# A change to a kernel

A Trainium2 kernel in Tile. Each change is traced through the code before it is run; then its result is given, and at the end why.

## The inputs

From the reference program:

~~~python
D_MODEL = 1024
BATCH = 1
SEQ = 512
DEPTH = 1
HG_WIDTH = D_MODEL // 2
HG_HEAD_DIM = 128
HG_HEADS = HG_WIDTH // HG_HEAD_DIM
ML_WIDTH = D_MODEL - HG_WIDTH
ML_V_DIM = 128
ML_HEADS = ML_WIDTH // ML_V_DIM
ML_QK_DIM = ML_V_DIM // 2
D_MIX = HG_WIDTH + ML_WIDTH
CONV_WIDTH = 4
D_FF = 2816
CHUNK = 64
EPS = 1e-6
SPLIT_SIZES = (HG_WIDTH, HG_WIDTH, HG_WIDTH, HG_WIDTH,
               ML_HEADS * ML_QK_DIM, ML_HEADS * ML_QK_DIM,
               ML_WIDTH, ML_WIDTH,
               ML_HEADS, ML_HEADS)
D_IN = 4 * HG_WIDTH + 2 * ML_HEADS * ML_QK_DIM + 2 * ML_WIDTH + 2 * ML_HEADS
kernel_name = "hymba_hgrn2_mlstm_macaron_sandwich"
_drawn_inputs = setup_inputs
def setup_inputs(seed: int = 0) -> dict:
    key = jax.random.key(seed)
    ks = jax.random.split(key, 16)
    nrm = jax.random.normal
    gate_bias = jnp.concatenate([
        0.1 * nrm(ks[8], (DEPTH, ML_HEADS)),
        jnp.linspace(3.0, 6.0, ML_HEADS)[None, :] + 0.1 * nrm(ks[9], (DEPTH, ML_HEADS))], axis=-1)
    return {
        "x": nrm(ks[0], (BATCH, SEQ, D_MODEL), jnp.float32),
        "norm_pre": 1.0 + 0.05 * nrm(ks[1], (DEPTH, 3, D_MODEL)),
        "norm_post": 1.0 + 0.05 * nrm(ks[2], (DEPTH, 3, D_MODEL)),
        "ffn1_w_in": nrm(ks[3], (DEPTH, D_MODEL, 2 * D_FF)) * D_MODEL ** -0.5,
        "ffn1_w_out": nrm(ks[4], (DEPTH, D_FF, D_MODEL)) * D_FF ** -0.5,
        "w_mix_in": nrm(ks[5], (DEPTH, D_MODEL, D_IN)) * D_MODEL ** -0.5,
        "conv_w": nrm(ks[6], (DEPTH, CONV_WIDTH, 2 * ML_HEADS * ML_QK_DIM)) * CONV_WIDTH ** -0.5,
        "conv_b": 0.02 * nrm(ks[7], (DEPTH, 2 * ML_HEADS * ML_QK_DIM)),
        "mlstm_gate_bias": gate_bias,
        "hgrn_lb_logits": 0.5 * nrm(ks[10], (DEPTH + 1, HG_WIDTH)),
        "hgrn_norm": 1.0 + 0.05 * nrm(ks[11], (DEPTH, HG_WIDTH)),
        "mlstm_norm": 1.0 + 0.05 * nrm(ks[12], (DEPTH, ML_WIDTH)),
        "w_mix_out": nrm(ks[13], (DEPTH, D_MIX, D_MODEL)) * D_MIX ** -0.5,
        "ffn2_w_in": nrm(ks[14], (DEPTH, D_MODEL, 2 * D_FF)) * D_MODEL ** -0.5,
        "ffn2_w_out": nrm(ks[15], (DEPTH, D_FF, D_MODEL)) * D_FF ** -0.5,
    }
def setup_inputs(seed=0):
    import zlib
    import numpy as np
    out = dict(_drawn_inputs(seed))
    spreads = {}
    factors = {'conv_b': 4.876}
    for name, (base, spread) in spreads.items():
        noise = np.random.default_rng([zlib.crc32(name.encode()), seed]).standard_normal(out[name].shape)
        drawn = base * np.exp(spread * noise) if base else spread * noise
        out[name] = __import__('jax').numpy.asarray(drawn.astype(out[name].dtype))
    for name, factor in factors.items():
        out[name] = (out[name] * factor).astype(out[name].dtype)
    return out
~~~

## The kernel

This version passes the check below. Parts that the changes do not touch are left out, as marked.

~~~python
from collections import deque
from contextlib import ExitStack, contextmanager
import concourse.bass as bass
import concourse.tile as tile
from concourse import mybir
from concourse.masks import make_identity
F32 = mybir.dt.float32
F32R = mybir.dt.float32r
AF = mybir.ActivationFunctionType
ALU = mybir.AluOpType
PSUM = bass.MemoryType.PSUM
P = 128
T = 512
D = 1024
FF = 2816
NT = T // P
ND = D // P
NF = FF // P
EPS = 1e-6
RAW, WBUF, PAD, LATE, FAR = 3, 4, 128, 112, 64
PAIRS = NF // 2
EARLY = 2
HALF = T // 2
KH = ND // 2
FILL = (15, 12, 3, 4)
NH = 4
W = 512
HQ, HF, HI, HG, MQ, MV, MO, MG = 0, 512, 1024, 1536, 2048, 2560, 3072, 3584
LEVELS = (1, 64, 32, 16, 8, 4, 2)
TINY = 1e-37
OUT = ("p0 p1 k3 p5 p6 k4 p7 p8 p10 b2 p9".split(), "r9 b2 p0 k3 p1 k4 p10 p5 p6 p7 p8".split())
I32 = mybir.dt.int32
HEAD = 3
HEADS = [("c1", 0), ("c3", 0), ("c2", 0), ("c4", 0), ("p1", 1), ("e1", 0), ("e3", 0)]
HEADS += [("e2", 0), ("p1", 2), ("p2", 1), ("e4", 0), ("p2", 2)]
ORDER = HEADS + [(p, 1) for p in ("p7", "p5", "p3", "p6")] + [("p5", 2), ("p7", 2), ("p3", 2), ("p4", 1), ("p6", 2)]
# ... lines 37 to 42 left out
    def __init__(self, key, src, a, b, ring="raw", depth=3, ahead=3, group=None):
        self.key, self.src, self.a, self.b, self.ring, self.depth, self.ahead = key, src, a, b, ring, depth, ahead
        self.group = group
class Item:
    def __init__(self, key, loads, rows=None, adds=(), dst=None, then=None, late=None, defer=False, apart=False):
        self.apart = apart
        self.key, self.loads, self.rows, self.adds, self.dst, self.then, self.late = key, loads, rows, adds, dst, then, late
        self.defer = defer
        self.reads = {key, *(k for pair in adds for k in pair)}
class Layer:
    def __init__(self, ctx, tc, aps):
# ... lines 54 to 56 left out
        pool = lambda name, **kw: ctx.enter_context(tc.tile_pool(name=name, bufs=1, **kw))
        self.cp, self.wp, self.sp, self.psp = pool("cp"), pool("wp"), pool("sp"), pool("psp", space=PSUM)
        self.dp = pool("dp", space=bass.MemoryType.DRAM)
        self.uid, self.hold, self.pend = 0, (), ()
        self.wt, self.free, self.slot = None, deque(range(WBUF)), {}
        self.ident = self.cp.tile([P, P], F32, name="ident")
        make_identity(nc, self.ident)
        self.nhalf = self.cp.tile([P, 8], F32, name="nhalf")
        nc.gpsimd.memset(self.nhalf, -0.5)
        self.xs = self.cp.tile([P, NT, D], F32, name="xs")
        x = self.xt = self.cp.tile([P, 8 * D + PAD], F32R, name="xq")
        self.at = (0, 2 * D + PAD, 4 * D + PAD, 6 * D + PAD)
        self.xq = [x[:, o : o + 2 * D].rearrange("p (b k t) -> p b k t", b=2, k=KH) for o in self.at]
        self.x0 = tuple(x[:, o : o + D].rearrange("p (k t) -> p k t", k=KH) for o in (0, D + 16))
        self.prm = self.cp.tile([P, 36], F32, name="prm")
    def name(self, s):
        self.uid += 1
        return f"{s}_{self.uid}"
    def ps(self):
        return self.psp.tile([P, 512], F32, tag="ps", bufs=8, name=self.name("ps"))
    def col(self, n=1):
        return self.sp.tile([P, n], F32, tag=f"col{n}", bufs={1: 12}.get(n, 4), name=self.name("col"))
    def gain(self, tag, row):
        g = self.cp.tile([P, D], F32, tag=tag, bufs=1, name=self.name(tag))
        self.nc.sync.dma_start(g, row.broadcast_to([P, D]))
        return g
    def gain_pe(self, tag, row):
        nc = self.nc
        g = self.cp.tile([P, D], F32, tag=tag, bufs=1, name=self.name(tag))
        r = self.hf[0:1, 14:16, :].rearrange("p a t -> p (a t)")
        nc.sync.dma_start(r, row)
        one = self.st("one", P)[:1]
        nc.gpsimd.memset(one, 1.0)
        self.spare = self.ps()
        self.spin(2)
        for h in range(2):
            ps = self.ps()
            v = slice(512 * h, 512 * h + 512)
            nc.tensor.matmul(ps, one, r[:, v], start=True, stop=True)
            nc.vector.tensor_copy(g[:, v], ps)
        return g
    def spin(self, n):
        for _ in range(n):
            self.nc.tensor.matmul(self.spare[:, :P], self.ident, self.ident, start=True, stop=True)
    def mm3(self, ps, sh, sl, mh, ml, start, stop, **kw):
        mm = self.nc.tensor.matmul
        mm(ps, sh, mh, start=start, stop=False, **kw)
        mm(ps, sh, ml, start=False, stop=False, **kw)
        mm(ps, sl, mh, start=False, stop=stop, **kw)
    def xop(self, k, part, t0, t1):
        if t1 - t0 == T:
            one, two = self.at[k // KH], self.at[2 + k // KH]
            whole = self.xt[:, one:]
            step = list(whole.ap)[0]
            return bass.AP(whole.tensor, whole.offset + part * D + k % KH * HALF, [list(step), [two - one, 2], [1, HALF]])
        q = self.xq[2 * (t0 // HALF) + k // KH]
        return q[:, part, k % KH, t0 % HALF : (t1 - 1) % HALF + 1]
# ... lines 114 to 138 left out
    def load_due(self, n):
        lds = self.due.pop(n, ())
        for ld in lds:
            pool = self.wp if ld.ring == "raw" else self.hpool
            self.raw[ld.key] = pool.tile([P, ld.a, ld.b], F32, tag=ld.ring, bufs=ld.depth, name=self.name(ld.ring))
        for ld in sorted(lds, key=lambda ld: self.first[ld.key]):
            self.load(ld)
    def start_loads(self):
        lds = self.due[-1]
        self.due[-1] = []
        load, self.load = self.load, lambda ld: None
        self.due[-1] = lds
        self.load_due(-1)
        self.load = load
        return deque(sorted(lds, key=lambda ld: self.first[ld.key]))
    def load(self, ld):
        self.nc.sync.dma_start(self.raw[ld.key], ld.src)
    def split(self):
        nc = self.nc
        it = self.items.popleft()
        raw = self.raw[it.key]
        _, a, b = raw.shape
        if it.dst:
            w = it.dst()
        else:
            if self.wt is None:
                self.wt = self.wp.tile([P, (2 * D + 128) * WBUF], F32R, name="w")
            n = self.free.popleft()
            o = PAD + (2 * D + 128) * n - 16 * (it.late if it.late is not None else b == 512)
            w = self.wt[:, o : o + 2 * D].rearrange("p (b k t) -> p b k t", b=2, k=a)
            if it.apart:
                w = tuple(self.wt[:, v : v + D].rearrange("p (k t) -> p k t", k=a) for v in (o, o + D + 16))
            self.slot[id(w)] = n, w
        hi, lo = self.both(w)
        self.ready.append((w, it.dst is not None))
        rows = it.rows
        if rows is None:
            yield from self.cast(hi, lo, raw, it.defer)
        else:
            for j in range(a):
                nc.scalar.activation(hi[:, j], raw[:, j], AF.Copy, scale=rows[:, j : j + 1])
            yield
            for j in range(a):
                nc.vector.scalar_tensor_tensor(
                    lo[:, j], raw[:, j], rows[:, j : j + 1], hi[:, j].bitcast(F32), op0=ALU.mult, op1=ALU.subtract
                )
        with self.behind(*self.hold):
            for out, other in it.adds:
                o, c = self.raw[out], self.raw[other]
                nc.gpsimd.tensor_tensor(o, o, c, op=ALU.add)
        if it.then:
            it.then(raw)
        self.load_due(self.done)
        self.done += 1
        yield
# ... lines 194 to 207 left out
    def flush(self):
        for f in self.pend:
            f()
        self.pend = ()
    def both(self, w):
        return w if isinstance(w, tuple) else (w[:, 0], w[:, 1])
    def place(self, t, a, late=False):
        o = LATE if late else 0
        return t[:, o : o + 2 * D].rearrange("p (b k t) -> p b k t", b=2, k=a)
    def feed(self, most=WBUF):
        while self.items and self.alive + sum(not own for _, own in self.ready) < most:
            for _ in self.split():
                pass
    def pull(self, feed=True):
        if feed:
            self.feed()
        w, own = self.ready.popleft()
        self.alive += not own
        return w
    def drop(self, w):
        if id(w) in self.slot:
            self.alive -= 1
            self.free.append(self.slot.pop(id(w))[0])
    def rpow(self, ss, a, b):
        nc = self.nc
        n = ss.shape[1]
        m, r = self.col(n), self.col(n)
        nc.gpsimd.tensor_scalar(m, ss, a, b, op0=ALU.mult, op1=ALU.add)
        nc.gpsimd.tensor_tensor(r, m, self.nhalf[:, :n], op=ALU.pow)
        return r
    def turn(self, src, h):
        pt = self.ps()
        for c in range(4):
            k = 4 * h + c
            self.nc.tensor.transpose(pt[:, c * P : (c + 1) * P], src[:, k * P : (k + 1) * P], self.ident)
        return pt.rearrange("p (c t) -> p c t", c=4)
    def two(self, dst, i, src):
        v = slice((i % 2) * P, (i % 2 + 1) * P)
        self.nc.scalar.copy(dst[:, 0, :, v], src)
        return self.nc.vector.tensor_tensor(dst[:, 1, :, v], src, dst[:, 0, :, v].bitcast(F32), op=ALU.subtract)
    def to_t(self, i, src, halves=(0, 1)):
        for h in halves:
            low = self.two(self.xq[2 * (i // 2) + h], i, self.turn(src, h))
        return low
    def part(self, i, h, src):
        pv = self.turn(src, h)
        v = slice(i * P, (i + 1) * P)
        hi, lo = (q[:, :, v] for q in self.left["p2" if h else "p1"])
        yield
        self.nc.scalar.copy(hi, pv)
        yield
        self.nc.vector.tensor_tensor(lo, pv, hi.bitcast(F32), op=ALU.subtract)
        yield
        self.nc.scalar.copy(self.xf[h][:, :, v], pv)
        yield
# ... lines 263 to 295 left out
    def to_s(self, i, src):
        if i < 2:
            for h in range(2):
                g = self.part(i, h, src)
                for _ in range(3):
                    next(g)
                self.copies.append(g)
        else:
            self.gs.append(self.sums(i, src))
            next(self.gs[-1])
    def junk(self):
        return self.sp.tile([P, 512], F32, tag="junk", bufs=1, name=self.name("junk"))
    def rms(self, halves, scale=1.0):
# ... lines 309 to 311 left out
        for h in range(2):
            ss, m = self.col(), self.col()
            self.square = nc.scalar.activation(self.junk(), halves[h], AF.Square, accum_out=ss)
            nc.gpsimd.tensor_scalar(m, ss, s2 / D, b, op0=ALU.mult, op1=ALU.add)
            b = m
            yield m
        r = self.col()
        self.pow = nc.gpsimd.tensor_tensor(r, b, self.nhalf[:, :1], op=ALU.pow)
        yield r
    def pre(self, i, g):
        nc = self.nc
        x = self.xs[:, i, :]
        *_, r = self.rms([x[:, :512], x[:, 512:]])
        xn = self.xn_tile(i)
        for h in range(2):
            v = slice(512 * h, 512 * h + 512)
            scaled = nc.vector.scalar_tensor_tensor(xn[:, v], x[:, v], r, g[:, v], op0=ALU.mult, op1=ALU.mult)
        self.normed = [self.square, scaled]
        return xn
    def post0(self, ps, g, scale):
        y = self.st("y")
        parts = [ps]
        rms = self.rms(parts, scale)
        self.mean = next(rms)
        self.nc.vector.tensor_tensor(y, ps, g[:, :512], op=ALU.mult)
        return y, parts, rms
    def post1(self, i, y, parts, rms, ps, g):
        nc = self.nc
        parts.append(ps)
        next(rms)
        nc.vector.tensor_tensor(ps, ps, g[:, 512:], op=ALU.mult)
        r = next(rms)
        for h, v in enumerate((y, ps)):
            x = self.xs[:, i, 512 * h : 512 * h + 512]
            added = nc.vector.scalar_tensor_tensor(x, v, r, x, op0=ALU.mult, op1=ALU.add)
        self.added = [self.square, added]
    @contextmanager
    def behind(self, *instructions):
        with ExitStack() as stack:
            for i in instructions:
                stack.enter_context(self.tc.issue_after(i.ins))
            yield
    def end(self, y, ps, g, s, store):
        nc, i = self.nc, NT - 1
        with self.tc.manual_schedule():
            ss, m, r = self.col(), self.col(), self.col()
            nc.scalar.activation(self.junk(), ps, AF.Square, accum_out=ss)
            nc.vector.tensor_scalar(m, ss, s * s / D, self.mean, op0=ALU.mult, op1=ALU.add)
            nc.gpsimd.tensor_tensor(r, m, self.nhalf[:, :1], op=ALU.pow)
            nc.vector.tensor_tensor(ps, ps, g[:, 512:], op=ALU.mult)
            for h, t in enumerate((y, ps)):
                x = self.xs[:, i, 512 * h : 512 * h + 512]
                nc.vector.scalar_tensor_tensor(x, t, r, x, op0=ALU.mult, op1=ALU.add)
                store(i, (h,))
    def last(self, mm, ys, acc, g, after, trans, head, end=0):
# ... lines 367 to 378 left out
    def in_mm(self, ps, w, t0, t1):
        hs = [(t, t + HALF) for t in range(t0, t1, HALF)]
        for k in range(ND):
            self.in_k(ps, w, k, hs)
    def in_k(self, ps, w, k, hs):
        mm = self.nc.tensor.matmul
        for n, (a, b) in enumerate(((0, 0), (0, 1), (1, 0))):
            for m, (u0, u1) in enumerate(hs):
                mm(
                    self.cols(ps, u0, u1), self.both(w)[a][:, k, :], self.xop(k, b, u0, u1),
                    start=k + n + m == 0, stop=k == ND - 1 and n == 2, skip_group_check=True,
                )
    def cols(self, ps, u0, u1):
        return ps.rearrange("p (h t) -> p h t", h=2) if u1 - u0 == T else ps[:, u0:u1]
    def head_mm(self, w):
        ps = self.ps()
        for m, (a, b) in enumerate(((0, 0), (1, 0), (0, 1))):
            for k in range(ND):
                self.nc.tensor.matmul(
                    ps[:, :HALF], self.both(w)[a][:, k, :], self.xop(k, b, 0, HALF), start=m + k == 0, stop=m == 2 and k == ND - 1
                )
        self.head.append((w, ps))
    def border(self, one, steps, ys, acc, g, gain):
# ... lines 402 to 407 left out
        def deal(i):
            for j, m in steps[i]:
                one(j, m)
        def squares(i):
            pres.append(self.pre_steps(i, gp))
            go(pres[i])
        def scaled(i):
            xn[i] = next(pres[i])
        def turned(i):
            pts[i] = [self.turn(xn[i], h) for h in range(2)]
        v = lambda i: slice((i % 2) * P, (i % 2 + 1) * P)
        dst = lambda i, h, n: self.xq[2 * (i // 2) + h][:, n, :, v(i)]
        def high(i):
            for h in range(2):
                nc.scalar.copy(dst(i, h, 0), pts[i][h])
        def low(i):
            for h in range(2):
                nc.vector.tensor_tensor(dst(i, h, 1), pts[i][h], dst(i, h, 0).bitcast(F32), op=ALU.subtract)
        deal(0)
        for _ in range(3):
            go(posts[0])
        squares(0)
        deal(1)
        go(posts[1])
        go(posts[1])
        scaled(0)
        go(posts[1])
        squares(1)
        for m in range(4):
            one(2, m)
        turned(0)
        go(posts[2])
        go(posts[2])
        scaled(1)
        go(posts[2])
        high(0)
        for m in range(3):
            one(3, m)
        squares(2)
        low(0)
        turned(1)
        high(1)
        one(3, 3)
        low(1)
        go(posts[3])
        scaled(2)
        go(posts[3])
        go(posts[3])
        self.head_mm(self.pull(False))
        turned(2)
        w2, w3 = self.split(), self.split()
        go(w2)
        go(w3)
        squares(3)
        high(2)
        for w in (w2, w3):
            for _ in w:
                pass
        scaled(3)
        low(2)
        self.head_mm(self.pull(False))
# ... lines 469 to 474 left out
    def post_steps(self, i, y, parts, rms, ps, g):
        parts.append(ps)
        next(rms)
        r = next(rms)
        yield
        self.nc.vector.tensor_tensor(ps, ps, g[:, 512:], op=ALU.mult)
        yield
        for h, v in enumerate((y, ps)):
            x = self.xs[:, i, 512 * h : 512 * h + 512]
            self.nc.vector.scalar_tensor_tensor(x, v, r, x, op0=ALU.mult, op1=ALU.add)
        yield
    def pre_steps(self, i, g):
        x = self.xs[:, i, :]
        *_, r = self.rms([x[:, :512], x[:, 512:]])
        yield
        xn = self.xn_tile(i)
        for h in range(2):
            v = slice(512 * h, 512 * h + 512)
            self.nc.vector.scalar_tensor_tensor(xn[:, v], x[:, v], r, g[:, v], op0=ALU.mult, op1=ALU.mult)
        yield xn
    def xn_tile(self, i):
        if i % 2:
            return self.hf[:, 16:18, :].rearrange("p a t -> p (a t)")
        return self.sp.tile([P, D], F32, tag="xn", bufs=1, name=self.name("xn"))
    def open_ffn(self, ctx):
        hp = self.hpool = ctx.enter_context(self.tc.tile_pool(name=self.name("hp"), bufs=1))
        self.hf = hp.tile([P, NF, T], F32, name=self.name("hf"))
        self.xf = [self.hf[:, j : j + 2, :].rearrange("p a (b t) -> p (a b) t", t=HALF) for j in (NF - 4, NF - 2)]
        sq = [hp.tile([P, 2 * D + PAD], F32R, tag="s", bufs=3, name=self.name("sq")) for _ in range(3)]
        hp.tile([P, 64], F32, name=self.name("pad"))
# ... lines 505 to 512 left out
        self.gs, self.held, self.copies = [], {}, []
# ... lines 514 to 519 left out
        ps = self.bank[into, t] = self.bank.get((into, t)) or self.ps()
# ... lines 521 to 533 left out
    def half(self, t, n):
        return self.hf[:, 2 * t : 2 * t + 2, HALF * n : HALF * (n + 1)]
    def two_by(self, ps):
        return ps.rearrange("p (a t) -> p a t", a=2)
    def after(self, p, t):
# ... lines 539 to 555 left out
        elif p == "p5":
            u = self.u[t] = self.st("u")
            tt(self.two_by(u), self.two_by(bank["p5", t]), h1, ALU.subtract)
        elif p == "p6":
            u = self.u.pop(t)
            q = self.q[t] = self.st("q")
            tt(q, bank["p6", t], u, ALU.add)
            tt(h1, self.two_by(q), self.two_by(bank["p7", t]), ALU.subtract)
# ... lines 564 to 567 left out
    def lag(self):
        while self.later:
            self.later.popleft()()
    def holes(self):
        for _ in range(4):
            self.ps()
    def ffn_head(self, trans):
        norm, seen = self.normed, self.col()
        norm.append(self.nc.gpsimd.tensor_copy(seen, self.hf[:, 17, T - 1 :]))
        self.hold = norm[2:]
        self.full_split()
# ... lines 579 to 582 left out
            for g in self.copies:
                next(g)
            for _ in range(2):
                self.full_split()
        S = lambda: [next(g) for g in self.gs]
        then = {("e1", 0): S, ("e3", 0): S, ("e2", 0): S, ("e4", 0): S}
        for n, (p, t) in enumerate(HEADS):
            if n > 3:
                with self.behind(self.lowed):
                    self.feed()
            self.lag()
            self.prod(p, t, False)
            self.after(p, t)
            if n == 0:
                with self.behind(*norm):
                    trans(2)
            elif n == 2:
                trans(3)
            elif (p, t) in then:
                then[p, t]()
        self.hold = ()
        self.holes()
    def start(self, norm, xn):
        norm(0)
        norm(1)
        q = [[self.part(i, h, xn[i]) for h in range(2)] for i in range(2)]
        step = lambda *gs: [next(g) for g in gs]
        self.spin(3)
        step(q[0][0], q[0][1], q[0][0])
        self.spin(2)
        split = self.split()
        step(q[1][0], q[1][1])
        next(split)
        step(q[1][0])
        next(split)
        step(q[0][0], q[1][0])
        head = deque(HEADS)
        def prod():
            p, t = head.popleft()
            self.prod(p, t, False)
            return lambda: self.after(p, t)
        prod()
        self.full_split()
        step(q[0][1], q[1][1], q[0][1], q[1][1])
        prod()
        self.full_split()
        norm(2)
        c2 = prod()
        self.full_split()
        norm(3)
        step(q[0][0], q[0][1], q[1][0], q[1][1])
        self.full_split()
        self.to_s(2, xn[2])
        c4 = prod()
        c2()
        self.to_s(3, xn[3])
        p11 = prod()
        self.full_split()
        c4()
# ... lines 642 to 669 left out
    def full_split(self):
        for _ in self.split():
            pass
    def ffn_in(self):
        for p, t in ORDER[len(HEADS) :]:
            self.feed()
            self.lag()
            self.prod(p, t)
            self.after(p, t)
            if t == PAIRS - 1 and p in ("p7", "p6"):
                self.hs.append(self.h_tile(len(self.hs)))
        self.feed()
        self.lag()
    def h_place(self):
        return self.place(self.hpool.tile([P, 2 * D + PAD], F32R, tag="s", bufs=3, name=self.name("hs")), 2, True)
    def h_tile(self, k2, dst=None, defer=False):
        t = self.h_place() if dst is None else dst
        for _ in self.cast(t[:, 0], t[:, 1], self.hf[:, 2 * k2 : 2 * k2 + 2, :], defer):
            pass
        return t
    def ffn_out(self, gpost_row, scale, after, trans, head):
        LAST = 4
# ... lines 692 to 698 left out
        def more(n):
            while made[0] < min(n, len(seq)):
                h, k2, kind = seq[made[0]]
                if kind == "k" and k2 not in kept:
                    kept[k2] = self.h_tile(k2, homes.popleft()), self.s_tile(k2, homes.popleft())
                elif kind == "s" or kind == "b" and k2 not in kept:
                    kept[k2] = self.h_tile(k2), self.s_tile(k2)
                elif kind == "p":
                    kept[k2] = self.h_tile(k2, flat(self.xq[3]) if made[0] == len(seq) - 1 else None), None
                hs.append(kept[k2])
                made[0] += 1
        def out_mm(ps, w, h, i, first=False, stop=False):
            for kk in range(2):
                s = slice(i * P, (i + 1) * P)
                self.mm3(ps, h[:, 0, kk, s], h[:, 1, kk, s], w[:, 0, kk, :], w[:, 1, kk, :], first and kk == 0, stop and kk == 1, skip_group_check=True)
# ... lines 714 to 730 left out
        def gather(sums, pairs):
            x, y = (self.hf[:, 2 * k : 2 * k + 2, :].rearrange("p t (c v) -> p t c v", c=2) for k in pairs)
            u = self.sp.tile([P, D], F32, tag="xn", bufs=1, name=self.name("u2"))[:, :512]
            two = lambda t: t.rearrange("p (t v) -> p t v", t=2)
            self.flush()
            self.nc.scalar.copy(x[:, :, 0], two(sums[1]))
            add(two(u), two(sums[6]), x[:, :, 0])
            add(x[:, :, 1], two(sums[5]), two(u))
            add(y[:, :, 0], two(sums[7]), two(u))
            add(y[:, :, 1], two(sums[5]), y[:, :, 0])
            return [t[:, i].rearrange("p c v -> p (c v)") for t in (x, y) for i in range(2)]
# ... lines 742 to 793 left out
        steps = {0: [(0, 0), (0, 1), (1, 0), (0, 2), (0, 3)], 1: [(1, 1), (1, 2), (1, 3)]}
        def one(j, m):
            w = ws[m][1]
            out_mm(acc[j], w, hs[m][0], j, False, m == LAST - 1)
            if m == LAST - 1 and j < (2 if head else 3):
                add(acc[j], acc[j], terms[j])
            if j == NT - 1:
                self.drop(w)
        if head:
            with self.tc.manual_schedule():
                self.border(one, steps, ys, acc, g, after)
            return
        def mm(i):
            for j, m in steps.get(i) or [(i, m) for m in range(LAST)]:
                one(j, m)
                yield LAST - 1 - m
        self.last(mm, ys, acc, g, after, trans, lambda trans: None, 1.0 / scale)
    def fill(self, n):
        for _ in range(n):
            while self.jobs:
                try:
                    next(self.jobs[0])
                    break
                except StopIteration:
                    self.jobs.popleft()
    def until(self, name):
        while name not in self.got:
            self.fill(1)
    def job_f(self, name, then):
        w, ps = self.pull(), self.ps()
        for k in range(ND):
            self.in_k(ps, w, k, [(0, T)])
            if k < ND - 1:
                yield
        self.drop(w)
        then(ps)
        self.got.add(name)
        yield
    def t_mm(self, ps, w, k, kk, i):
        s = (i * P, (i + 1) * P)
        self.mm3(ps, self.xop(k, 0, *s), self.xop(k, 1, *s), w[:, 0, kk, :], w[:, 1, kk, :], k == 0, k == ND - 1)
# ... lines 835 to 850 left out
    def mix_items(self):
        w, wo = self.w_mix_in[0], self.w_mix_out[0]
        made = []
        def early():
            return tuple(self.hpool.tile([P, ND, P], F32R, tag="raw2", bufs=5, name=self.name("early")) for _ in range(2))
        def item(src, a, b, rows=None, dst=None, late=None):
            key = ("mix", len(made))
            made.append(Item(key, [Load(key, src, a, b)], rows, dst=dst, late=late))
        def f(c0):
            for n in range(4):
                src = w[:, c0 + n * P : c0 + (n + 1) * P].rearrange("(k p) f -> p k f", p=P)
                item(src, ND, P, dst=early if c0 == HF and n < EARLY else None, late=int(c0 != HF))
        pair = lambda m, k2, c0: m[k2 * 2 * P : (k2 + 1) * 2 * P, c0 : c0 + 512].rearrange("(k p) d -> p k d", p=P)
        def t(c0):
            for k2 in range(4):
                item(pair(w, k2, c0), 2, 512)
# ... lines 867 to 885 left out
        def load(t, r, group=None):
            ring = ("raw", 3) if t % 2 == 0 and r != "c" else ("raw2", 5)
            k, c = int(r in "cd"), int(r in "bd")
            c0 = c * FF + t * 2 * P
            src = w_in[k * 4 * P : (k + 1) * 4 * P, c0 : c0 + 2 * P].rearrange("(k p) f -> p k f", p=P)
            return Load((name, t, r), src, KH, 2 * P, *ring, 8, group)
# ... lines 892 to 900 left out
            for n, k2, kind in self.outs(h):
                src = w_out[k2 * 2 * P : (k2 + 1) * 2 * P, h * 512 : (h + 1) * 512].rearrange("(k p) d -> p k d", p=P)
                key = (name, "out", h, k2)
                made.append(Item(key, [Load(key, src, 2, 512, "raw2", 5, 8)], then=self.w_sums if kind in "kbs" else None, late=1 + (kind in "kbs"), apart=kind in "kbs"))
                if kind in "kbs":
                    made.append(Item(key, (), late=2, defer=True))
                if h == n == 0:
                    made.append(Item((name, PAIRS - 1, "a"), ()))
        return made
    def outs(self, h):
        return [(n, int(e[1:]), e[0]) for n, e in enumerate(OUT[h])]
    def w_sums(self, raw):
        sub = lambda out, a, b: self.nc.vector.tensor_tensor(out, a, b, op=ALU.subtract)
        (b11, b12), (b21, b22) = ((raw[:, k, :HALF], raw[:, k, HALF:]) for k in range(2))
        sub(b11, b12, b11)
        sub(b12, b22, b12)
        sub(b22, b22, b11)
        sub(b21, b21, b22)
    def s_tile(self, k2, dst=None):
        tt = lambda out, a, b, op: self.nc.vector.tensor_tensor(out, a, b, op=op)
        (a11, a21), (a12, a22) = ((self.hf[:, 2 * k2 + k, :HALF], self.hf[:, 2 * k2 + k, HALF:]) for k in range(2))
        tt(a22, a22, a21, ALU.add)
        tt(a21, a11, a21, ALU.subtract)
        tt(a11, a22, a11, ALU.subtract)
        tt(a12, a12, a11, ALU.subtract)
        return self.h_tile(k2, dst, True)
    def small_params(self):
        nc = self.nc
        mc = self.cp
        rows = self.sp.tile([36, P], F32, tag="junk", bufs=1, name="rows")
        nc.sync.dma_start(rows[0:16, :], self.conv_w[0].rearrange("j (c p) -> (j c) p", p=P))
        nc.sync.dma_start(rows[16:20, :], self.conv_b[0].rearrange("(c p) -> c p", p=P))
        nc.sync.dma_start(rows[20:28, :], self.hgrn_lb_logits.rearrange("r (c p) -> (r c) p", p=P))
        nc.sync.dma_start(rows[28:32, :], self.hgrn_norm[0].rearrange("(c p) -> c p", p=P))
        nc.sync.dma_start(rows[32:36, :], self.mlstm_norm[0].rearrange("(c p) -> c p", p=P))
        pt = self.ps()
        nc.tensor.transpose(pt[:, :36], rows, self.ident[:36, :36])
        nc.vector.tensor_copy(self.prm, pt[:, :36])
        l0, l1 = self.prm[:, 20:24], self.prm[:, 24:28]
        mx, e0, e1 = self.col(4), self.col(4), self.col(4)
        nc.vector.tensor_tensor(mx, l0, l1, op=ALU.max)
        nc.vector.tensor_tensor(e0, l0, mx, op=ALU.subtract)
        nc.vector.tensor_tensor(e1, l1, mx, op=ALU.subtract)
        nc.scalar.activation(e0, e0, AF.Exp)
        nc.scalar.activation(e1, e1, AF.Exp)
        nc.vector.tensor_tensor(e1, e0, e1, op=ALU.add)
        nc.vector.reciprocal(e1, e1)
        self.lb = mc.tile([P, 4], F32, name="lb")
        nc.vector.tensor_tensor(self.lb, e0, e1, op=ALU.mult)
        self.oml = mc.tile([P, 4], F32, name="oml")
        nc.vector.tensor_scalar(self.oml, self.lb, -1.0, 1.0, op0=ALU.mult, op1=ALU.add)
        self.gb = mc.tile([36, 1], F32, name="gb")
        nc.gpsimd.memset(self.gb, 0.0)
        bias = self.mlstm_gate_bias[0].rearrange("(g h) -> g h", g=2)
        for g in range(2):
            nc.sync.dma_start(self.gb[32 * g : 32 * g + 4, :], bias[g].rearrange("(h o) -> h o", o=1))
        self.tiny = mc.tile([P, 1], F32, name="tiny")
        nc.gpsimd.memset(self.tiny, TINY)
        self.one = mc.tile([P, 1], F32, name="one")
        nc.gpsimd.memset(self.one, 1.0)
    def masks(self, mc, mb):
        nc = self.nc
        self.ones = mb.tile([P, 32], F32, name="ones")
        nc.gpsimd.memset(self.ones, 1.0)
        self.D = mb.tile([P, 16, 32], F32, name="D")
        nc.gpsimd.memset(self.D, 0.0)
        n16 = len(LEVELS)
        self.mask = mb.tile([P, n16, 16], I32, name="mask")
        self.eye = mb.tile([P, 32], I32, name="eye")
        wide = self.st("wide", dt=I32)[:, : 64 * n16].rearrange("p (n c) -> p n c", n=n16)
        square = self.st("square", P, dt=I32)
        nc.gpsimd.memset(wide, 1)
        for n, c in enumerate(LEVELS):
            m = wide[:, n, :].rearrange("p (b c) -> p b c", c=c)
            pat = [[-2 * c, 64 // c], [0, c]]
            nc.gpsimd.affine_select(m, m, pattern=pat, compare_op=ALU.is_ge, fill=0.0, base=0, channel_multiplier=1)
            pat = [[2 * c, 64 // c], [0, c]]
            nc.gpsimd.affine_select(m, m, pattern=pat, compare_op=ALU.is_ge, fill=0.0, base=c - 1, channel_multiplier=-1)
        nc.gpsimd.memset(square, 1)
        nc.gpsimd.affine_select(
            square, square, pattern=[[1, P]], compare_op=ALU.is_equal, fill=0.0, base=0, channel_multiplier=-1
        )
        for b in range(4):
            r = slice(32 * b, 32 * b + 32)
            nc.gpsimd.tensor_copy(self.mask[r], wide[r, :, 16 * b : 16 * b + 16])
            nc.gpsimd.tensor_copy(self.eye[r], square[r, r])
    def forget_gates(self, mb):
        nc = self.nc
        self.kk, self.G = [], []
        fs = []
        for p in range(2):
            f = (self.sp, mb)[p].tile([P, 2, T], F32, tag=("xn", "tmp")[p], bufs=1, name=self.name("f"))
# ... lines 993 to 1000 left out
        for p, f in enumerate(fs):
# ... lines 1002 to 1006 left out
            kk = mb.tile([P, 2, T], F32, tag="kk", bufs=2, name=self.name("kk"))
# ... lines 1008 to 1011 left out
        for p, f in enumerate(fs):
            G = mb.tile([P, 2, T], F32, tag="G", bufs=2, name=self.name("G"))
            for a in range(2):
                for c in range(NT):
                    s = slice(c * P, (c + 1) * P)
                    nc.vector.tensor_tensor_scan(G[:, a, s], self.one.broadcast_to([P, P]), f[:, a, s], 0.0, op0=ALU.mult, op1=ALU.add)
            self.G.append(G)
            self.fill(4)
    def st(self, name, n=512, dt=F32):
        return self.sp.tile([P, n], dt, tag="st", bufs=4, name=self.name(name))
    def hgrn_decays(self, p):
        nc = self.nc
        G, H = self.G[p], self.kk[p]
        nc.scalar.activation(H, H, AF.Ln, bias=self.tiny)
        nc.vector.tensor_tensor(H, G, H, op=ALU.subtract)
        chunks = lambda t: t.rearrange("p a (c t) -> p (a c) t", c=NT)
# ... lines 1028 to 1034 left out
        d = self.sp.tile([P, 2, T], F32, tag="xn", bufs=1, name=self.name("ek"))
# ... lines 1036 to 1038 left out
    def hgrn_edges(self, p, d):
        nc = self.nc
        qd = self.qd[:, 2 * p : 2 * p + 2, :]
        nc.vector.tensor_tensor(qd, self.q[p][:, :, P:], qd, op=ALU.mult)
        for a in range(2):
            pt = self.ps()
            for c in range(NT - 1):
                nc.tensor.transpose(pt[:, c * P : (c + 1) * P], d[:, a, c * P : (c + 1) * P], self.ident)
            nc.scalar.copy(self.kdt[:, 2 * p + a, :], pt[:, : 3 * P])
    def hgrn_lowest(self, p):
# ... lines 1049 to 1052 left out
        one = self.sp.tile([P, 2, T], F32, tag="xn", bufs=1, name=self.name("one"))
        near = self.st("near")
        nc.vector.tensor_tensor(one, q, kk, op=ALU.mult)
        nc.vector.tensor_tensor(near, by2(q)[:, :, 1], by2(one)[:, :, 1], op=ALU.subtract)
        nc.vector.tensor_tensor(near, near, by2(kk)[:, :, 0], op=ALU.mult)
        yield
        sc = self.ps()
        for v, t, w in ((sc[:, :256], one.rearrange("p a (c t) -> p (a c) t", c=NT), 32), (sc[:, 256:384], near.rearrange("p (n t) -> p n t", n=8), 16)):
            for b in range(4):
                nc.tensor.matmul(
# ... lines 1063 to 1071 left out
    def put(self, p, n, sc):
        c = LEVELS[n]
        if c > 16:
            so = self.sT[:, 8 * p : 8 * p + 8, :].rearrange("p n (b two c) -> p n b two c", two=2, c=c)[:, :, :, 1, :]
            sc3 = sc.rearrange("p (n b c) -> p n b c", n=8, c=c)
            for b in range(64 // c):
                r = slice(2 * c * b, 2 * c * b + c)
                self.nc.scalar.copy(so[r, :, b], sc3[r, :, b])
            return
        so = self.D[:, 8 * p : 8 * p + 8, :].rearrange("p n (b two c) -> p n b two c", two=2, c=c)[:, :, :, 1, :]
        mk = self.mask[:, n : n + 1, :].broadcast_to([P, 8, 16]).rearrange("p n (b c) -> p n b c", c=c)
        self.masked = self.nc.vector.copy_predicated(so, mk, sc[:, :128].rearrange("p (n b c) -> p n b c", n=8, c=c))
    def spread(self, p):
        for b in range(4):
            r = slice(32 * b, 32 * b + 32)
            self.nc.scalar.copy(self.sT[r, 8 * p : 8 * p + 8, r], self.D[r, 8 * p : 8 * p + 8, :])
    def hgrn_level(self, p, n, ke):
# ... lines 1089 to 1092 left out
        blk = lambda t: flat(t).rearrange("p (b two c) -> p b two c", two=2, c=c)
        qe = self.st("qe")
        qe3 = qe.rearrange("p (b c) -> p b c", c=c)
        el = self.st("el")
        el3 = el.rearrange("p (b c) -> p b c", c=c)
        ref = blk(G)[:, :, 0, c - 1 : c].broadcast_to([P, 512 // c, c])
# ... lines 1099 to 1120 left out
    def hgrn_levels(self, p, kes, per, low, then=lambda: None, ahead=None):
        L = [low] + [self.hgrn_level(p, n, kes[n % 2]) for n in range(1, len(LEVELS))]
        N = len(L)
# ... lines 1124 to 1162 left out
        for c, ps in zip(chunks, banks):
# ... lines 1164 to 1171 left out
    def gate_weights(self, mc, mb):
        nc = self.nc
        raw = mb.tile([P, ND, 8], F32, name="graw")
        nc.sync.dma_start(raw, self.w_mix_in[0][:, MG : MG + 8].rearrange("(k p) f -> p k f", p=P))
        self.gw = mb.tile([P, ND, 100], F32R, name="gw")
        nc.gpsimd.memset(self.gw.bitcast(I32), 0)
        for g in range(2):
            hi, lo = (self.gw[:, :, c0 + 32 * g : c0 + 32 * g + 4] for c0 in (0, 64))
            r = raw[:, :, 4 * g : 4 * g + 4]
            nc.gpsimd.tensor_copy(hi, r)
            nc.gpsimd.tensor_tensor(lo, r, hi.bitcast(F32), op=ALU.subtract)
    def job_rows(self):
        ps = self.ps()[:100]
# ... lines 1185 to 1191 left out
        self.z = self.mb.tile([36, 2, T], F32, tag="tmp", bufs=1, name="z")
        self.nc.scalar.copy(self.z[:, 1], ps[64:100])
        self.nc.vector.scalar_tensor_tensor(self.z[:, 0], ps[0:36], self.gb, self.z[:, 1], op0=ALU.add, op1=ALU.add)
        self.got.add("rows")
        yield
    def gate_rows(self, mc):
# ... lines 1198 to 1200 left out
        t = self.sp.tile([P, T], F32, tag="junk", bufs=1, name="rowt")
        M, B = t[0:4], t[32:36]
        nc.vector.scalar_tensor_tensor(lf, x, -1.0, x, op0=ALU.mult, op1=ALU.min)
        nc.scalar.activation(lf, lf, AF.Exp)
        nc.scalar.activation(lf, lf, AF.Ln, bias=1.0)
        self.fill(3)
        nc.vector.scalar_tensor_tensor(lf, x, 0.0, lf, op0=ALU.min, op1=ALU.subtract)
        nc.vector.tensor_tensor_scan(B, self.one[32:36].broadcast_to([4, T]), lf, 0.0, op0=ALU.mult, op1=ALU.add)
        nc.vector.tensor_copy(b, B)
        nc.vector.tensor_tensor(i, i, b, op=ALU.subtract)
        nc.vector.tensor_tensor_scan(M, i, i, 0.0, op0=ALU.max, op1=ALU.max)
        self.fill(3)
        nm = mc.tile([4, T], F32, name="nm2")
        nc.vector.tensor_scalar(nm, M, -1.0, None, op0=ALU.mult)
        rows = self.dp.tile([4, T], F32, name="mrows")
        nc.gpsimd.dma_start(rows, nm)
        self.nm = []
        for p, tag in enumerate(("gpre", "gpost")):
            t = self.cp.tile([P, D], F32, tag=tag, bufs=1, name=self.name(tag)).rearrange("p (a t) -> p a t", a=2)
            nc.gpsimd.dma_start(t, rows[2 * p : 2 * p + 2].rearrange("(o a) t -> o a t", o=1).broadcast_to([P, 2, T]))
            self.nm += [t[:, 0], t[:, 1]]
        nc.vector.tensor_tensor(b, b, M, op=ALU.add)
        nc.scalar.activation(b, b, AF.Exp, scale=-1.0)
        self.fill(1)
        def by_tokens():
            pt = self.ps()
            for c in range(NT):
                s = slice(c * P, (c + 1) * P)
                nc.tensor.transpose(pt[:, 4 * c : 4 * c + 4], i[:, s], self.ident[:4, :4])
                nc.tensor.transpose(pt[:, 16 + 4 * c : 20 + 4 * c], b[:, s], self.ident[:4, :4])
            self.aT = mc.tile([P, NT, NH], F32, name="aT")
            self.emT = mc.tile([P, NT, NH], F32, name="emT")
            nc.vector.tensor_copy(self.aT, pt[:, 0:16].rearrange("p (c h) -> p c h", c=NT))
            nc.vector.tensor_copy(self.emT, pt[:, 16:32].rearrange("p (c h) -> p c h", c=NT))
        return by_tokens
    def conv(self, n, ps):
        nc = self.nc
        x = self.st("cx")
        nc.scalar.copy(x, ps)
        tap = lambda j: self.prm[:, 4 * j + n : 4 * j + n + 1]
        y = self.qk[:, n, :]
        nc.scalar.activation(y, ps, AF.Identity, scale=tap(3), bias=self.prm[:, 16 + n : 17 + n])
        for j in range(3):
            s = 3 - j
            nc.vector.scalar_tensor_tensor(y[:, s:], x[:, : T - s], tap(j), y[:, s:], op0=ALU.mult, op1=ALU.add)
    def mlstm_gains(self, h):
        nc = self.nc
        e = self.st("e")
        e4 = e.rearrange("p (c t) -> p c t", c=NT)
        nc.vector.tensor_tensor(
# ... lines 1251 to 1253 left out
        nc.scalar.activation(e, e, AF.Exp)
        nc.gpsimd.affine_select(
            e4, e4, pattern=[[0, NT], [1, P]], compare_op=ALU.is_ge, fill=0.0, base=0, channel_multiplier=-1
        )
        return e
    def mlstm_scores(self, mc):
        nc = self.nc
        nend = mc.tile([P, NH, NT], F32, name="nend")
# ... lines 1262 to 1265 left out
        self.pT = mc.tile([P, NH, T], F32, name="pT")
        self.qdm = mc.tile([P, 2, 3 * P], F32, name="qdm")
        self.kw = mc.tile([P, 2, 3, P], F32, name="kw")
        self.C = mc.tile([P, 2, 3, 129], F32, name="C")
        w = mc.tile([P, NT, NH], F32, name="w")
# ... lines 1271 to 1275 left out
        for p in range(2):
            d = mc.tile([P, 3 * P], F32, tag="dq", bufs=2, name=self.name("dq"))
# ... lines 1278 to 1332 left out
    def hgrn_values(self, c):
# ... lines 1334 to 1340 left out
        sq = self.sp.tile([P, 512], F32, tag="junk", bufs=1, name=self.name("sq"))
# ... lines 1342 to 1352 left out
    def mlstm_values(self, c):
# ... lines 1354 to 1371 left out
        of = lambda t, a: t.rearrange("p (q a v) -> p a q v", q=2, a=2)[:, a]
        sq = self.sp.tile([P, 512], F32, tag="junk", bufs=1, name=self.name("sq"))
# ... lines 1374 to 1385 left out
        f = self.rpow(ss, 1.0 / P, EPS)
        nc.gpsimd.tensor_tensor(f, f, r, op=ALU.mult)
        yield
        for p in range(2):
# ... lines 1390 to 1396 left out
    def stages(self, G, n):
        for _ in range(3):
            for g in G:
                next(g)
            self.fill(n)
    def mixer(self):
        nc, tc = self.nc, self.tc
        self.got, self.jobs = set(), deque()
        with tc.tile_pool(name="ma", bufs=1) as ma:
            self.vh = ma.tile([P, NT, NH, P], F32, name="vh")
            self.vm = ma.tile([P, NT, NH, 129], F32, name="vm")
            self.qk = ma.tile([P, NT, T], F32, name="qk")
            self.sT = ma.tile([P, 16, P], F32, name="sT")
            self.qd = ma.tile([P, NH, 3 * P], F32, name="qd")
            self.kdt = ma.tile([P, NH, 3 * P], F32, name="kdt")
            self.S = self.kdt.rearrange("p h (c v) -> p h c v", v=P)
            self.eend = ma.tile([P, 16], F32, name="eend")
            with tc.tile_pool(name="mb", bufs=1) as mb:
                self.mb = mb
                kes = [mb.tile([P, 2, T], F32, name=f"ke{n}") for n in range(2)]
                self.q = [mb.tile([P, 2, T], F32, tag="q", bufs=2, name=f"q{p}") for p in range(2)]
# ... lines 1418 to 1432 left out
                with tc.issue_after(self.pow.ins):
                    nc.gpsimd.memset(self.sT, 0.0)
                    self.masks(ma, mb)
                    nc.gpsimd.memset(self.vm[:, :, :, P : P + 1], 1.0)
                self.until("hq3")
                for n in range(NH):
                    nc.scalar.activation(self.q[n // 2][:, n % 2], qps[n], AF.Silu)
                low = [self.hgrn_lowest(p) for p in range(2)]
                self.hgrn_levels(0, kes, FILL[0], low[0], ahead=low[1])
                self.until("rows")
                nc.scalar.activation(self.qk, self.qk, AF.Silu)
                self.hgrn_levels(1, kes, FILL[1], low[1], self.gate_rows(ma))
            with tc.tile_pool(name="mc", bufs=1) as mc:
                self.y = mc.tile([P, NT, D], F32, name="y")
# ... lines 1447 to 1450 left out
                with self.behind(self.masked):
                    self.mlstm_scores(mc)
                self.jobs.append(self.job_t("mo", self.gate_mo))
                for pair in ((0, 1), (2, 3)):
# ... lines 1455 to 1465 left out
    def gate_mo(self, i, ps):
        nc = self.nc
        def gate():
            g = self.st("mo")
            nc.scalar.activation(g, ps, AF.Sigmoid)
            y = self.y[:, i, W:]
            nc.vector.tensor_tensor(y, y, g, op=ALU.mult)
        if i == NT - 1:
            self.late_gate = gate
        else:
            gate()
# ... lines 1477 to 1492 left out
    def mix_out1(self, *then):
        acc = [self.ps() for _ in range(NT)]
        ws = [self.pull() for _ in range(4)]
        def mm4(i):
            for k2, w in enumerate(ws):
                for kk in range(2):
                    self.t_mm(acc[i], w, 2 * k2 + kk, kk, i)
                if i == NT - 1:
                    self.drop(w)
                yield 3 - k2
        self.last(mm4, self.ys, acc, self.g, *then)
def layer(tc, aps):
    with ExitStack() as ctx:
        L = Layer(ctx, tc, aps)
# ... lines 1507 to 1514 left out
        def norm(i, row=None):
            if i == 0 and row is not None:
                gp[0] = L.gain("gpre", pre[row : row + 1, :])
            xn[i] = L.pre(i, gp[0])
        def trans(i):
            L.to_t(i, xn[i])
        def trans_s(i):
            L.to_s(i, xn[i])
        def store(i, halves=(0, 1)):
            for h in halves:
                v = slice(512 * h, 512 * h + 512)
                nc.sync.dma_start(out[0, i * P : (i + 1) * P, v], L.xs[:, i, v])
        with ExitStack() as f1:
            L.open_ffn(f1)
            with tc.manual_schedule():
                first = L.start_loads()
                gp[0] = L.gain_pe("gpre", pre[0:1, :])
                for i in range(NT):
                    for h in range(2):
                        v = slice(512 * h, 512 * h + 512)
                        (nc.scalar if i < 2 and h else nc.sync).dma_start(L.xs[:, i, v], x[0, i * P : (i + 1) * P, v])
                    if i:
                        L.load(first.popleft())
# ... lines 1538 to 1551 left out
_INS = [
    "x", "norm_pre", "norm_post", "ffn1_w_in", "ffn1_w_out", "w_mix_in", "conv_w", "conv_b", "mlstm_gate_bias",
    "hgrn_lb_logits", "hgrn_norm", "mlstm_norm", "w_mix_out", "ffn2_w_in", "ffn2_w_out",
]
_OUTS = [((1, 512, 1024), "float32")]
def kernel(**inputs):
# ... lines 1558 to 1564 left out
    for name in _INS:
        a = _np.ascontiguousarray(inputs[name])
        arrays[f"in_{name}_dram"] = a
        args.append(nc.dram_tensor(f"in_{name}_dram", a.shape, _mybir.dt.from_np(a.dtype), kind="ExternalInput").ap())
    for i, (shape, dtype) in enumerate(_OUTS):
        dt = _mybir.dt.from_np(_np.dtype(dtype))
        args.append(nc.dram_tensor(f"out_{i}_dram", shape, dt, kind="ExternalOutput").ap())
# ... lines 1572 to 1576 left out
~~~

## The check

Each version is built for the chip and then run in the instruction-level simulator with its race detector on. The run must end, and the outputs must be finite and agree with the reference within bounds. A version can fail by a data race, a semaphore race, a deadlock, NaN or inf, wrong values, a read of memory that it has not written, or a refusal by the build. The simulator fills memory that was never written with NaN and refuses most reads of bytes that still belong to an earlier tile. Tile gives a tile its slot at its first write; tiles of one tag take their slots in the order in which the code first writes them, while other ready work may be reordered; a deadlock over slots is found when the kernel is built. The race detector takes semaphore waits and drains, with what follows from them, as order. Queue order serves between TensorE's matmuls and transposes, except in the row-tile case below; on another engine it does not order a compute instruction's write after an earlier compute instruction's read, whatever the distance. It also counts as data races, when nothing orders them, two engines on one PSUM bank and 32-partition quadrant, reads included; two matmuls from different row tiles of one tiling mode into one bank and quadrant; and two Pool instructions in which different Q7 cores both read or both write the same 16 partitions, the cores being counted from each operand's start partition. A wait on an engine's compute instruction covers its earlier compute instructions. Most reads of SBUF or PSUM bytes last written under another tensor's name are refused, padding included.

## Change 1, to the kernel above

~~~diff
--- before.py
+++ after.py
@@ -436,6 +436,7 @@
         for m in range(4):
             one(2, m)
         turned(0)
+        self.params()
         go(posts[2])
         go(posts[2])
         scaled(1)
@@ -927,12 +928,23 @@
     def small_params(self):
         nc = self.nc
         mc = self.cp
-        rows = self.sp.tile([36, P], F32, tag="junk", bufs=1, name="rows")
+        rows = self.rows = self.st("near")[:36, :P]
         nc.sync.dma_start(rows[0:16, :], self.conv_w[0].rearrange("j (c p) -> (j c) p", p=P))
         nc.sync.dma_start(rows[16:20, :], self.conv_b[0].rearrange("(c p) -> c p", p=P))
         nc.sync.dma_start(rows[20:28, :], self.hgrn_lb_logits.rearrange("r (c p) -> (r c) p", p=P))
         nc.sync.dma_start(rows[28:32, :], self.hgrn_norm[0].rearrange("(c p) -> c p", p=P))
         nc.sync.dma_start(rows[32:36, :], self.mlstm_norm[0].rearrange("(c p) -> c p", p=P))
+        self.gb = mc.tile([36, 1], F32, name="gb")
+        nc.gpsimd.memset(self.gb, 0.0)
+        bias = self.mlstm_gate_bias[0].rearrange("(g h) -> g h", g=2)
+        for g in range(2):
+            nc.sync.dma_start(self.gb[32 * g : 32 * g + 4, :], bias[g].rearrange("(h o) -> h o", o=1))
+        self.tiny = mc.tile([P, 1], F32, name="tiny")
+        nc.gpsimd.memset(self.tiny, TINY)
+        self.one = mc.tile([P, 1], F32, name="one")
+        nc.gpsimd.memset(self.one, 1.0)
+    def params(self):
+        nc, mc, rows = self.nc, self.cp, self.rows
         pt = self.ps()
         nc.tensor.transpose(pt[:, :36], rows, self.ident[:36, :36])
         nc.vector.tensor_copy(self.prm, pt[:, :36])
@@ -949,15 +961,6 @@
         nc.vector.tensor_tensor(self.lb, e0, e1, op=ALU.mult)
         self.oml = mc.tile([P, 4], F32, name="oml")
         nc.vector.tensor_scalar(self.oml, self.lb, -1.0, 1.0, op0=ALU.mult, op1=ALU.add)
-        self.gb = mc.tile([36, 1], F32, name="gb")
-        nc.gpsimd.memset(self.gb, 0.0)
-        bias = self.mlstm_gate_bias[0].rearrange("(g h) -> g h", g=2)
-        for g in range(2):
-            nc.sync.dma_start(self.gb[32 * g : 32 * g + 4, :], bias[g].rearrange("(h o) -> h o", o=1))
-        self.tiny = mc.tile([P, 1], F32, name="tiny")
-        nc.gpsimd.memset(self.tiny, TINY)
-        self.one = mc.tile([P, 1], F32, name="one")
-        nc.gpsimd.memset(self.one, 1.0)
     def masks(self, mc, mb):
         nc = self.nc
         self.ones = mb.tile([P, 32], F32, name="ones")
~~~

### Trace

1. The diff, hunk by hunk.
   - `border`: `self.params()` is issued after `turned(0)` and before `go(posts[2])`.
   - `small_params`: `rows` moves from tag "junk" (bufs 1, `sp`) to `self.st("near")[:36, :P]`, tag "st" (bufs 4, [128, 512] F32), and is kept as `self.rows`. The gb, tiny and one tiles move up unchanged.
   - `params`: new method with the transpose into a fresh PSUM tile, the copy to `self.prm`, and the lb/oml arithmetic.
   - The old place of gb, tiny and one is deleted.

2. Space. A [36, 128] F32 request under "junk" was below that tag's maximum of 512 columns set by `junk()`, so "junk" keeps 2 KiB. "st" stays 4 slots of 2 KiB. `cp` receives the same gb, tiny, one, lb and oml. No growth arises.

3. Where is `small_params` called? The call stands in left-out lines of `layer` or `mixer`, so its position relative to `border` is not shown. `params` needs `self.rows`, so the call has to precede the first `border` run. The unchanged call and the deliberate split into loads and arithmetic fit a call before or inside the first FFN's output, but no printed line proves it.

4. How often does `border` run? `ffn_out` enters it under `if head:`. `border` calls `self.head_mm`, which fills `self.head`, and it prepares the next FFN's left operand or the mixer's. `head_mm` uses `self.xop(k, b, 0, HALF)` with ND weight tiles, which fits the first `f(c0)` items of `mix_items`. FFN2's ending uses `self.last` with `end=1.0 / scale`, and `mix_out1` uses `self.last` too. So `border` serves FFN1 only and `params` runs once: `lb` and `oml` are created once in `cp`.

5. The "st" ring. `rows` holds one of four slots from its first DMA until the transpose in `params`. Which "st" tiles come between? In FFN1, `after` takes `self.u[t] = self.st("u")` and `self.q[t] = self.st("q")`; `post0` takes `self.st("y")` for each of the row blocks; `gain_pe` takes `self.st("one", P)` early.

6. Rotation count. Tiles of a tag take slots in the order of first writes, and a slot becomes free when its tile's accesses are over. At `border`, four y tiles exist: `ys` is indexed by i for `posts[0]` to `posts[3]`, and each y is read by its `post_steps` final `scalar_tensor_tensor`. By the time of `turned(0)`, the posts run are: `posts[0]` thrice (y0 released), `posts[1]` thrice (y1 released). y2 and y3 remain. `rows` is released by the transpose in `params`, issued directly afterwards.

7. Are y0 to y3 all written before `border`? `border` takes `ys` as an argument, while `one` only adds the remaining products to `acc[j]`. `post0` is called with the first half's sums, therefore before `border`; the exact line is left out. If all four y tiles are live beside `rows`, five tiles want four slots. If `rows` is first written before y3, y3's first write waits for a release: of y0, y1 or y2 (each released in `border` by its `posts` entry), or of `rows`.

8. Does that wait close a cycle? `border` runs under `with self.tc.manual_schedule():`, so its instructions keep the written order. The vector multiply writing the fifth tile precedes `border` in the Vector queue. It would need y0, y1 or y2 released by a Vector instruction later in that queue, or `rows` released by the PE transpose issued after `deal(0)`, `deal(1)` and `turned(0)`. `turned(0)` needs `scaled(0)`, a Vector instruction after the blocked multiply. All these releases then lie behind the blocked write: a cycle.

9. Is the fifth tile real? It holds if `small_params` is called before the last y is first written and all ys stem from before `border`. `rows` must be loaded before `params`, and `border`'s printed part contains no such call. Before `border`, `terms` and the four `post0` calls belong to `ffn_out`. `post1`/`post_steps` require y, parts and rms per block, and `post_steps` takes y as a ready argument. `steps` in `ffn_out` fill `acc[j]` for the second half only, so all four first-half results are already consumed.

10. Could a y live outside "st"? `post0` says `y = self.st("y")` for every block. The slot size is one [128, 512] tile each, four y tiles exactly filling `bufs=4`. In the earlier version `rows` sat in "junk" and left the ring alone; its transpose followed at once.

11. Other parts. The transpose operand is [36, 128] F32 with `self.ident[:36, :36]`, legal, all rows 0 to 35 loaded. The extra `self.ps()` takes one of eight banks beside at most acc (4) and pts(0) (2), with `turned(1)` and `head_mm` later; the tile frees after the copy. The Exp activation ops and cols (`col4`, bufs 4, three taken) close.

12. Forecast. The ring "st" is full with four y tiles while `rows` must stay live into `border`; the fifth first write waits on a release behind itself. This is a deadlock found at build. The unseen call site of `small_params` is the main doubt.

Verdict before the run: it deadlocks (chance of passing: 30 in 100).

### Result

The version deadlocked.

~~~text
DeadlockException: Deadlock detected!
Tile raw2_236_3121 (needed by I-3122, InstDMACopy from kernel.py::155) is waiting for a slot of tag 'raw2' of pool 'hp_1' (bufs=5); all of that tag's slots are held by raw2_202_2889, raw2_204_2924, raw2_207_2964, raw2_209_2995, raw2_211_3051.
Tile y_224_3104 (needed by I-3110, InstTensorTensor from kernel.py::336) is waiting for a slot of tag 'st' of pool 'sp' (bufs=4); all of that tag's slots are held by near_73_613, y_212_3083, y_216_3090, y_220_3097.
Tile ps_231_3114 (needed by I-3186, InstMatmult from kernel.py::727) is waiting for a slot of tag 'ps' of pool 'psp' (bufs=8); all of that tag's slots are held by ps_187_2617, ps_228_3111, ps_229_3112, ps_230_3113, ps_232_3115, ps_233_3116, ps_234_3117, ps_235_3118.
If the tiles on a line above must be live at the same time, raise bufs= for their tag or give some of them another tag.
  line 1575, in kernel: with _tile.TileContext(nc) as tc:
~~~

## Trying a fix

Step 8 found this cycle. The message's second Tile line confirms it: y_224_3104, needed by I-3110 in post0, finds the four "st" slots held by near_73_613, y_212_3083, y_216_3090 and y_220_3097. The fix must start rows after y0 ends; posts[0] frees that slot without extra space.

~~~diff
--- before.py
+++ after.py
@@ -427,4 +427,5 @@
         for _ in range(3):
             go(posts[0])
+        self.load_params()
         squares(0)
         deal(1)
@@ -926,7 +927,6 @@
         tt(a12, a12, a11, ALU.subtract)
         return self.h_tile(k2, dst, True)
-    def small_params(self):
-        nc = self.nc
-        mc = self.cp
+    def load_params(self):
+        nc = self.nc
         rows = self.rows = self.st("near")[:36, :P]
         nc.sync.dma_start(rows[0:16, :], self.conv_w[0].rearrange("j (c p) -> (j c) p", p=P))
@@ -935,4 +935,7 @@
         nc.sync.dma_start(rows[28:32, :], self.hgrn_norm[0].rearrange("(c p) -> c p", p=P))
         nc.sync.dma_start(rows[32:36, :], self.mlstm_norm[0].rearrange("(c p) -> c p", p=P))
+    def small_params(self):
+        nc = self.nc
+        mc = self.cp
         self.gb = mc.tile([36, 1], F32, name="gb")
         nc.gpsimd.memset(self.gb, 0.0)
~~~

The third step of posts[0] ends y0, so rows, y1, y2 and y3 fill exactly four "st" slots, and no earlier multiply waits on rows. The transpose stays after turned(0). Its bank makes at most seven live beside acc and pts[0]. The raw2 and ps waits in the message likely follow from the blocked multiply. Risks are left-out scheduling around border and the five new DMAs in the sync queue; the odds still favour a pass. Chance of passing: 82 in 100.

The patched version passed the check.

The run confirms that starting `rows` once y0 has ended cures the cycle, though the patched version was not run on a chip. "must start rows after y0 ends" is too strong: a transpose before the y tiles would also break it. "five new DMAs" are the old ones, moved; the change's early loading is given up. How `posts[0]` is built is left out, and the raw2 and ps readings were not tested apart.

## Why change 1 failed

Tiles of one tag take slots in the order of their first writes and keep them until their last access; a first write whose every possible release is ordered behind it can never go. The first half is Tile's stated behaviour, and the message's holders bear it out. Before the change `rows` lay on "junk" and was transposed directly after its loads, so the four y tiles had "st" to themselves.

On a chip. The build stops while the instructions are being ordered, so no program exists and nothing reaches a chip.

The trace in hindsight. Steps 7 and 8 decided it, and both hold. Step 12 is false in "The ring "st" is full with four y tiles": the message shows three y tiles and `near`, the fourth y waiting. The message adds a wait for a PSUM tile, which the trace did not follow; step 11 counted banks only around the new `self.ps()`. That wait and the raw2 one did not show again in the patched version, which fits consequences of the blocked multiply. Steps 3, 4 and 9 rested on left-out lines: the call site of `small_params`, the single use of `border`, and the place of the `post0` calls. The holder list settles that `near` was written before the fourth y and was still held when that y was needed.

To carry over. When a change moves a tile to a shared tag or delays a tile's last reader, count that tag's live tiles between the first write and that reader. For each first write that finds the tag full, check that some release it can wait for is not itself ordered behind that write.
